# A change to a kernel

A Trainium2 kernel in raw Bass. Each change is traced through the code before it is run; then its result is given, and at the end why.

## The inputs

From the reference program:

~~~python
D_MODEL = 1024
BATCH = 1
SEQ = 256
DEPTH = 2
HEAD_DIM = 64
ROT_DIM = HEAD_DIM // 4
ROPE_THETA = 500000.0
EPS = 1e-6
Q_BLOCK = 128
A_HEADS = 4
IDX_HEADS = 8
IDX_DIM = 64
INDEX_TOPK = 256
B_HEADS = 4
MOBA_BLOCK = 256
MOBA_TOPK = 3
MOBA_Q_CHUNK = 16
C_HEADS = 4
C_VDIM = 2 * HEAD_DIM
D_FF = 2816
WIDTH_A = A_HEADS * HEAD_DIM
WIDTH_B = B_HEADS * HEAD_DIM
WIDTH_C = C_HEADS * C_VDIM
MIX_WIDTH = WIDTH_A + WIDTH_B + WIDTH_C
IN_SPLITS = (A_HEADS * HEAD_DIM, HEAD_DIM, HEAD_DIM, IDX_HEADS * IDX_DIM, IDX_DIM, IDX_HEADS,
             B_HEADS * HEAD_DIM, B_HEADS * HEAD_DIM, B_HEADS * HEAD_DIM,
             C_HEADS * 2 * HEAD_DIM, C_HEADS * 2 * HEAD_DIM, C_HEADS * C_VDIM,
             D_MODEL, D_MODEL, D_MODEL)
IN_WIDTH = sum(IN_SPLITS)
GDN_HEADS = 8
GDN_DK = 128
GDN_DV = 128
GDN_CONV = 4
CHUNK = 64
CNV_CH = 1024
CNV_K = 31
W_Q = GDN_HEADS * GDN_DK
W_K = GDN_HEADS * GDN_DK
W_V = GDN_HEADS * GDN_DV
W_Z = GDN_HEADS * GDN_DV
W_BETA = GDN_HEADS
def setup_inputs(seed=0):
    out = dict(first_inputs(seed))
    for name, value in second_inputs(seed + 1).items():
        if name != "x":
            out[name + "_2"] = value
    return out
def setup_inputs(seed=0):
    import zlib
    import numpy as np
    out = dict(_drawn_inputs(seed))
    spreads = {}
    factors = {'ffn1_norm_pre_2': 3.247,
     'ffn1_norm_post_2': 4.784,
     'mix_norm_post_2': 3.25,
     'gdn_norm_w_2': 11.846,
     'cnv_pw1_b_2': 4.087,
     'cnv_ln_g_2': 9.733,
     'cnv_ln_b_2': 4.214,
     'ffn2_norm_pre_2': 4.865,
     'ffn2_norm_post_2': 20.233,
     'cnv_b_o_2': 7.399}
    for name, (base, spread) in spreads.items():
        noise = np.random.default_rng([zlib.crc32(name.encode()), seed]).standard_normal(out[name].shape)
        drawn = base * np.exp(spread * noise) if base else spread * noise
        out[name] = __import__('jax').numpy.asarray(drawn.astype(out[name].dtype))
    for name, factor in factors.items():
        out[name] = (out[name] * factor).astype(out[name].dtype)
    return out
~~~

## The kernel

This version passes the check below. Parts that the changes do not touch are left out, as marked.

~~~python
import itertools
import math
from contextlib import ExitStack
import numpy as np
import concourse.bass as bass
from concourse import mybir
F32 = mybir.dt.float32
F32R = mybir.dt.float32r
I32 = mybir.dt.int32
ALU = mybir.AluOpType
ACT = mybir.ActivationFunctionType
AX = mybir.AxisListType
# ... lines 13 to 17 left out
LAYERS = 2
# ... lines 19 to 27 left out
SLOTS = 4
# ... lines 29 to 34 left out
PLAIN = 7
# ... lines 36 to 38 left out
PAIR_AT = (4 * PLAIN, 4 * PLAIN + PAIR_SLOTS + FRONT)
FFN_TILES = 4 * PLAIN + len(PAIRS) * PAIR_SLOTS + FB
# ... lines 41 to 66 left out
TILE_OF_LOAD = [i for i, loaded in enumerate(LOADED) if loaded]
# ... lines 68 to 89 left out
    def __init__(self, sem, plan, name, env, once=False):
        self.sem, self.names, self.env, self.count, self.once = sem, [], env, 0, once
# ... lines 92 to 98 left out
    def at(self, event, lay=None):
# ... lines 100 to 102 left out
        lay = 0 if self.once else self.env.lay if lay is None else lay
        return lay * len(self.plan) + self.plan.index(event) + 1
class Tiles:
# ... lines 106 to 111 left out
    def turn(self, i=0):
        return self.number(i) // SLOTS + 1
# ... lines 114 to 123 left out
def program(nc, a, out, plan):
    env = Env()
    counted = bool(plan)
    env.lay, env.missing = 0, []
    tracks = {}
    with ExitStack() as ctx:
        def sb(name, shape, dt=F32):
            return ctx.enter_context(nc.sbuf_tensor(name, [P] + shape, dt))[:]
        def sem(name):
            return ctx.enter_context(nc.semaphore(name))
# ... lines 134 to 152 left out
        hid = sb("hid", [24 * S])
# ... lines 154 to 165 left out
        levels, tmask = masks[:, 0:7 * P].rearrange("p (l n) -> p l n", l=7), masks[:, 7 * P:8 * P]
        cmask = masks[:, 0:S]
        with nc.sbuf_tensor("sum_lows", [P, 6 * BLOCK], F32R) as t_lows, nc.sbuf_tensor("sums_first", [P, 4 * S], F32R) as t_sf:
            lows, sums_first = t_lows[:], t_sf[:]
        W = sb("W", [WIDE])
        ss = sb("ss", [5])
        rs = sb("rs", [4])
        consts = sb("consts", [4])
        cols1 = sb("cols1", [KB, ROWS1])
        cols2 = sb("cols2", [KB, ROWS2])
        small = sb("small", [SMALL])
        small2 = sb("small2", [LAYERS])
        lam = sb("lam", [LAYERS])
        gd = sb("gd", [2, 8])
        PS = ctx.enter_context(nc.psum_tensor("PS", [P, 8, 512], F32))
        landed = [sem(f"weights_landed_{i}") for i in range(SLOTS)]
        used = sem("weight_parts_used")
        hi_ready = sem("weight_high_part_ready")
        lo = [sem(f"weight_low_part_ready_{i}") for i in range(SLOTS)]
        xt_done = sem("activations_transposed")
        xh_made = sem("activation_high_parts_made")
        xl_made = sem("activation_low_parts_made")
        xn_made = sem("normed_residual_made")
        x_upd = sem("residual_updated")
        passed = {e: sem(f"wait_passed_{e}") for e in ("sync", "vector", "tensor", "gpsimd", "scalar")}
        x_in = [sem(f"x_loaded_{q}") for q in range(QT)]
        gains_in = sem("gains_loaded")
        late_in = sem("positions_and_lambda_loaded")
        params_in = sem("params_loaded")
        params2_in = sem("second_params_loaded")
        post_in = sem("post_gains_loaded")
        ba_in = sem("beta_and_decay_weights_loaded")
        out_done = sem("output_written")
        pro_pe, pro_act, pro_dve, pro_pool = (track("setup_" + e, True) for e in ("products", "scalar", "vector", "pool"))
        names = ("norm", "mix", "soft")
        first = {n: [track(f"first_{n}_{e}") for e in ("products", "scalar", "vector", "pool")] for n in names}
        first["ffn"] = [track(f"first_ffn_{e}") for e in ("products", "scalar", "vector")]
        second = {n: [track(f"second_{n}_{e}") for e in ("products", "scalar", "vector", "pool")] for n in
                  ("norm", "mix", "delta", "conv")}
        second["ffn"] = [track(f"second_ffn_{e}") for e in ("products", "scalar", "vector")]
        blocks_in = {n: sem(f"weight_block_loaded_{n}") for n in ("b11", "b12", "b21", "b22")}
        def bc(ap, n):
            return ap.unsqueeze(1).to_broadcast([ap.shape[0], n, ap.shape[1]])
        def bcl(ap, n):
            return ap.unsqueeze(2).to_broadcast([ap.shape[0], ap.shape[1], n])
        def bank(b, at=0, to=512):
            return PS[:, b, at:to]
        def stage1(lay, i):
            return 3 * lay + i
        def stage2(lay, i):
            return 3 * LAYERS + 3 * lay + i
        def slot(s):
            return ring[:, s, :]
        def hold(e, who, s, value):
            e.wait_ge(s, value)
            e.sem_inc(passed[who], 1)
        block = ctx.enter_context(nc.Block())
        off = [0]
        def view(width):
            at = off[0]
            off[0] += width
            assert off[0] <= WIDE, off[0]
            return W[:, at:at + width]
        rows = post
# ... lines 230 to 279 left out
        def load_params2(q):
            ld = loader(q, params2_in)
            for l in range(LAYERS):
                r = R2 * l
                for at, key in ((G_F1, "ffn1_norm_pre_2"), (G_P1, "ffn1_norm_post_2"), (G_MX, "mix_norm_pre_2"),
                                (G_PM, "mix_norm_post_2"), (G_F2, "ffn2_norm_pre_2"), (G_P2, "ffn2_norm_post_2"),
                                (W_B, "cnv_dw_b_2"), (LN_G, "cnv_ln_g_2"), (LN_B, "cnv_ln_b_2"), (B_O, "cnv_b_o_2")):
                    ld(rows[r + at:r + at + 1, :], a[key][l:l + 1, :])
                ld(rows[r + B_A:r + B_A + 2, :], a["cnv_pw1_b_2"][l].rearrange("(r d) -> r d", d=D))
                ld(rows[r + W_DW:r + W_DW + TAPS, :], a["cnv_dw_w_2"][l])
                ld(rows[r + W_CV:r + W_CV + 3 * CTAPS, :], a["gdn_conv_w_2"][l].rearrange("t (s d) -> (t s) d", d=D))
                ld(srow[l:l + 1, :], a["gdn_norm_w_2"][l:l + 1, :])
        N_PARAM2 = 16 * LAYERS * 14
        def load_parts(sp, t, parts):
            if t.load() >= SLOTS:
                before = TILE_OF_LOAD[t.load() - SLOTS]
                hold(sp, "sync", lo[before % SLOTS], before // SLOTS + 2)
# ... lines 297 to 317 left out
        def load_ffn(sp, t, ff, tag, lay, gate, up, down, mixer, before, between):
# ... lines 319 to 323 left out
            def pair_block(p, name, product):
                track_, tag_, lay_, p_ = before or (None,) * 4 if p == 0 else (ff, tag, lay, p - 1)
# ... lines 326 to 331 left out
            for c in range(PLAIN):
# ... lines 333 to 338 left out
                if c == 2:
                    between()
# ... lines 341 to 349 left out
            sp.dma_start(post, a[key][lay].unsqueeze(0).to_broadcast([P, D])).then_inc(post_in, 16)
        def load_ba(sp, lay):
            w = kmajor(a["mix_w_in_2"][lay])[:, :, M_BETA:M_BETA + 16]
            sp.dma_start(ba_in_tile.rearrange("p (k n) -> p k n", k=KB), w).then_inc(ba_in, 16)
        def load_step(sp, t, w, name, c, n):
            if name == "SA":
                for m in range(4):
                    dst = slot(t.load_slot())[:, 0:2 * n].rearrange("p (k n) -> p k n", k=2)
                    ks = slice(2 * m, 2 * m + 2)
                    load_parts(sp, t, [(dst[:, :, 0:SA_FRONT], w[:, ks, QA:QA + SA_FRONT]),
                                       (dst[:, :, SA_FRONT:n], w[:, ks, KI:KI + SA_BACK])])
            elif name == "VB":
                for m in range(4):
                    load_tile(sp, t, w[:, 2 * m:2 * m + 2, c:c + n])
            else:
                for m in range(KB * n // SLOT):
                    ks = SLOT // n
                    load_tile(sp, t, w[:, ks * m:ks * m + ks, c:c + n])
        @block.sync
        def _(sp):
            load_x(sp, 0)
            before = None
            for lay in range(LAYERS):
                t = Tiles(lay * T1)
                for half in range(2):
                    if half == 1:
                        w = kmajor(a["w_in"][lay])
                        for name, c, n in MIX1_TILES:
                            load_step(sp, t, w, name, c, n)
                        for key, blocks in (("w_branch", (2, 3, 0, 1, 4, 5, 6, 7)), ("w_out", range(KB))):
                            for c in blocks:
                                load_tile(sp, t, a[key][lay][c * P:(c + 1) * P, :])
                    def between(last=lay == LAYERS - 1 and half == 1):
                        if last:
                            load_params2(sp)
                    load_ffn(sp, t, first["ffn"], f"f{half}", lay, kmajor(a["ffn_w_gate"][lay, half]),
                             kmajor(a["ffn_w_up"][lay, half]), a["ffn_w_down"][lay, half],
                             (first["mix"], lay) if half == 1 else None, before, between)
                    before = (first["ffn"], f"f{half}", lay, 1)
                assert t.k == T1
            for lay in range(LAYERS):
                t = Tiles(lay * T2 + LAYERS * T1)
                for half in range(2):
                    if half == 1:
                        w = kmajor(a["mix_w_in_2"][lay])
                        for n_, (name, c, n) in enumerate(MIX2_TILES):
                            load_step(sp, t, w, name, c, n)
                            if name == "QKV0":
                                load_post(sp, stage2(lay, 1), lay, "mix_norm_post_2")
                        for key in ("gdn_w_o_2", "cnv_w_o_2", "mix_w_out_2"):
                            for c in range(KB):
                                load_tile(sp, t, a[key][lay][c * P:(c + 1) * P, :])
                    w = kmajor(a[f"ffn{half + 1}_w_in_2"][lay])
                    def between(lay=lay, half=half):
                        load_post(sp, stage2(lay, 2 * half), lay, f"ffn{half + 1}_norm_post_2")
                        if half == 0:
                            load_ba(sp, lay)
                    load_ffn(sp, t, second["ffn"], f"f{half}", lay, w[:, :, 0:DFF], w[:, :, DFF:2 * DFF],
                             a[f"ffn{half + 1}_w_out_2"][lay], (second["mix"], lay) if half == 1 else None, before, between)
                    before = (second["ffn"], f"f{half}", lay, 1)
                assert t.k == T2
            ov = out.rearrange("a (t p) d -> p (a t) d", p=P)
            for b in range(4):
                q, h = b // 2, slice(b % 2 * HALF, b % 2 * HALF + HALF)
                sp.wait_ge(x_upd, 4 * 3 * LAYERS * BLOCKS + (1 + b))
                sp.dma_start(ov[:, q, h], x[:, q, h]).then_inc(out_done, 16)
            sp.wait_ge(out_done, 16 * 4)
        off[0] = 0
        ybuf = view(2 * QT * 512).rearrange("p (i t n) -> p i t n", i=2, t=QT)
        va = view(QT * HD).rearrange("p (t n) -> p t n", t=QT)
# ... lines 420 to 461 left out
        half = [slice(b * HD, (b + 1) * HD) for b in range(2)]
# ... lines 463 to 497 left out
        def low_ready(pe, t, i=0):
            pe.wait_ge(lo[t.slot(i)], t.turn(i) + 1)
# ... lines 500 to 516 left out
        def low_sum(e, t, n, half=None):
# ... lines 518 to 529 left out
        def hidb(j, n=1):
            return hid[:, j * S:(j + n) * S]
# ... lines 532 to 553 left out
        def pe_down(pe, t, b0, tiles, rhs, ready, sig, middle=None, halves=False):
# ... lines 555 to 562 left out
            last = 2 if halves else 0
            for c in range(tiles - last):
# ... lines 565 to 585 left out
        def pe_down_tok(pe, t, tiles, lhs, ready, sig, by_half=False, between=lambda: None, inner=lambda: None,
                        before=lambda c: None):
# ... lines 588 to 599 left out
            for c in range(tiles - AHEAD):
                before(c)
# ... lines 602 to 606 left out
            for q in range(1 if by_half else QT):
                for i in range(AHEAD):
# ... lines 609 to 612 left out
                    elif i == AHEAD - 1:
                        between()
# ... lines 615 to 654 left out
        def pe_ffn(pe, t, ff, s, tag, first_at, by_half=False, between=lambda: None, down_at=None, inner=lambda: None):
            def turn(c):
                for q in range(QT):
                    pe.wait_ge(ff[2].sem, ff[2].at(f"{tag}.h{c}.{q}"))
                if c:
                    pe.wait_ge(ff[2].sem, ff[2].at(f"{tag}.hl{TURN_ORDER[TURN_ORDER.index(c) - 1]}"))
                for j in range(2):
                    for q in range(QT):
                        o = j * S + q * P
                        ins = nc.tensor.transpose(bank(4, o, o + P), act2[:, c % 2, q, j * P:(j + 1) * P], ident[:])
                ins.then_inc(ff[0].sem, ff[0].did(f"{tag}.ht{c}"))
# ... lines 666 to 669 left out
                        pe.wait_ge(xl_made, 16 * s + 8 * q + k + 1)
                    w = [z[:, t.slot(i), kk * HALF:(kk + 1) * HALF] for z in (wh, wl)]
                    one, ins = three(bank(GU_BANKS[c % 3][q]), xblk(k, q * P, (q + 1) * P), w, k == 0, k == KB - 1)
                    if kk == 0 and frees:
                        one.then_inc(used, 1)
                    if k == KB - 1:
                        ins.then_inc(ff[0].sem, ff[0].did(f"{tag}.gu{c}.{q}"))
            def plain(c):
                for kp in range(4):
                    low_ready(pe, t)
                    for kk in range(2):
                        k = 2 * kp + kk
                        w = [z[:, t.slot(), kk * HALF:(kk + 1) * HALF] for z in (wh, wl)]
                        for q in range(QT):
                            one, ins = three(bank(GU_BANKS[c % 3][q]), xblk(k, q * P, (q + 1) * P), w, k == 0, k == KB - 1)
                            if kk == 0 and q == 0:
                                one.then_inc(used, 1)
                            if k == KB - 1:
                                ins.then_inc(ff[0].sem, ff[0].did(f"{tag}.gu{c}.{q}"))
                    t.k += 1
                    if kp == 1:
                        turn(c - 1)
            def x_part(k0, q):
                return lambda k: xblk(k0 + k, q * P, (q + 1) * P)
            def sum_part(i, q):
                return lambda k: (sums_h[i][:, k, q * P:(q + 1) * P], sums_l[i][:, k, q * P:(q + 1) * P])
            def two_chunks(p):
                product = lambda n, part, start=False: pe_sum_product(pe, t, ff, tag, p, n, part, start)
                product("M1", x_part(0, 0), True)
                if p == 0:
                    pe.wait_ge(ff[2].sem, ff[2].at(f"{tag}.sl1"))
                product("M5", sum_part(1, 1), True)
                if p == 0:
                    turn(PLAIN - 1)
                pe.wait_ge(ff[1].sem, ff[1].at(f"{tag}.m1s.{p}"))
                product("M6", sum_part(0, 0))
                pe.wait_ge(ff[1].sem, ff[1].at(f"{tag}.m5s.{p}"))
                product("M3", sum_part(1, 0))
                pe.wait_ge(ff[1].sem, ff[1].at(f"{tag}.u2s.{p}"))
                product("M7", sum_part(0, 1))
                product("M2", x_part(4, 0), True)
                pe.wait_ge(ff[2].sem, ff[2].at(f"{tag}.c22.{p}"))
                product("M4", x_part(4, 1))
                t.k += PAIR_SLOTS
            for q in range(QT):
                for kp in range(4):
                    if q == 0:
                        low_ready(pe, t, kp)
                    gate_up(0, kp, q, kp, (kp == 0) if q == 0 else (kp > 0))
                    if q == 0 and kp == first_at:
                        pe_xt_ffn(pe, s, 1)
            t.k += 4
            for c in range(1, PLAIN):
                plain(c)
            two_chunks(0)
            def hblk(c, q):
                at = slice(c * S + q * P, c * S + (q + 1) * P)
                return hh[:, at], hl[:, at]
            def before(c):
                if c == FRONT:
                    two_chunks(1)
            def ready(c):
                for at, (one, other) in zip((0, FRONT), PAIRS):
                    if c == at + 1:
                        turn(other)
                    elif c == at + 2:
                        turn(one)
                if c % 2 == 0:
                    pe.wait_ge(ff[2].sem, ff[2].at(f"{tag}.hl{c // 2}"))
                if down_at is not None:
                    down_at(c)
            pe_down_tok(pe, t, FB, hblk, ready, (ff[0], tag + ".dn"), by_half, between, inner, before)
        def pe_mix1(pe, t, tr, so, s, lay):
# ... lines 743 to 753 left out
            def gate(between=lambda: None):
# ... lines 755 to 760 left out
                for m in range(2):
# ... lines 762 to 769 left out
                    if m == 0:
                        between()
                ins.then_inc(so[0].sem, so[0].did(f"gate{k}"))
            def turn(name):
                c = TURNED.index(name)
                if name != "QI":
                    pe.wait_ge(tr[2].sem, tr[2].at("y." + name))
                if name in ("SA", "QI"):
                    pe.wait_ge(tr[1].sem, tr[1].at("cp.KI" if name == "SA" else "cp.QI"))
                if c:
                    pe.wait_ge(tr[1].sem, tr[1].at("hd." + TURNED[c - 1]))
                for i in range(4):
                    for q in range(QT):
                        o = i % 2 * S + q * P
                        ins = nc.tensor.transpose(bank(4 + i // 2, o, o + P), ybuf[:, c % 2, q, i * P:(i + 1) * P], ident[:])
                ins.then_inc(tr[0].sem, tr[0].did("t." + name))
# ... lines 786 to 798 left out
            def after(name, m):
                if (name, m) == ("QI", 2):
                    turn("SA")
                elif (name, m) == ("VB", 2):
                    turn("QI")
# ... lines 804 to 807 left out
                elif (name, m) == ("QC", 2):
                    turn("BB")
                elif (name, m) == ("KC", 0):
                    index(4)
                elif (name, m) == ("KC", 2):
                    turn("QC")
# ... lines 814 to 852 left out
            for j in range(len(UNITS) + 2):
# ... lines 854 to 867 left out
                if j == 0:
                    gate(lambda: turn("KC"))
# ... lines 870 to 941 left out
        m2 = second["mix"]
# ... lines 943 to 1017 left out
        def pe_delta(pe, t):
# ... lines 1019 to 1033 left out
            def turn(l, c, src):
                for h in range(4):
                    for r in half:
                        ins = mm(PS[r, 3 + 2 * c, h * HD:(h + 1) * HD], src[c][r, h, :], ident[r, r], start=True, stop=True)
                did(ins, f"{g}.tr{l}.{c}")
            for g in range(2):
# ... lines 1040 to 1080 left out
                for c in range(QT):
# ... lines 1082 to 1085 left out
                    turn(0, c, Uc)
                fill()
                for l in range(1, 6):
                    for c in range(QT):
# ... lines 1090 to 1100 left out
                        if l > 1:
                            turn(l - 1, c, Tc)
# ... lines 1103 to 1114 left out
                for c in range(QT):
# ... lines 1116 to 1120 left out
                    turn(5, c, Tc)
# ... lines 1122 to 1190 left out
        def _(pe):
            pe.sem_inc(used, AHEAD)
            pe_setup(pe)
            for lay in range(LAYERS):
# ... lines 1195 to 1197 left out
                pe_ffn(pe, t, first["ffn"], s, "f0", 1, inner=lambda: pe_xt(
                    pe, s + 1, 0, sqt, lambda h: pe.wait_ge(xn_made, 4 * env.lay + 1 + h)))
                pe_mix1(pe, t, first["mix"], first["soft"], s + 1, lay)
                pe_ffn(pe, t, first["ffn"], s + 2, "f1", 1, False, lambda: pe_xt_ffn(pe, s + 3, 0),
# ... lines 1202 to 1232 left out
        def act_root(e, tr, lay, made, tag, col, n=1, bias=None):
# ... lines 1234 to 1242 left out
        def act_post(e, tr, lay, tag, q, made, scale=1.0):
# ... lines 1244 to 1263 left out
        def act_mix_in(e, t, tr, s, gain, post=None):
            lay = env.lay
            def stats(q):
                e.wait_ge(x_upd, 4 * s + 2 * q + 2)
                act_sum(e, tr, f"mix.ss{q}", q, x[:, q, :], sqt[:, q, :], D ** -0.5)
                act_root(e, tr, lay, f"mix.ss{q}", f"mix.{q}", q)
# ... lines 1270 to 1279 left out
            else:
# ... lines 1281 to 1287 left out
                e.wait_ge(tr[1].sem, tr[1].at("mix.1.rstd"))
# ... lines 1289 to 1291 left out
        def act_ffn(e, t, ff, tr, s, tag, gain, post=None, midway=lambda: None, more=1, chunk=lambda c: None,
# ... lines 1293 to 1321 left out
            high(e, t, 1)
            act_root(e, tr, env.lay, f"{tag}.ss1", tag, 0, QT)
            tables(SILU_TANH)
            high(e, t, 1)
            def silu(c):
                for q in range(QT):
                    e.wait_ge(ff[0].sem, ff[0].at(f"{tag}.gu{c}.{q}"))
                    if c == 0:
                        e.wait_ge(tr[1].sem, tr[1].at(f"{tag}.rstd"))
                    silu_of(c, q, bank(GU_BANKS[c % 3][q], 0, CHUNK))
            def silu_of(c, q, src):
                if c >= 2:
                    e.wait_ge(ff[0].sem, ff[0].at(f"{tag}.ht{c - 2}"))
                act_(act2[:, c % 2, q, :], src, ACT.Silu, scale=rs[:, q:q + 1]).then_inc(ff[1].sem, ff[1].did(f"{tag}.g{c}.{q}"))
            def turned(c):
                e.wait_ge(ff[0].sem, ff[0].at(f"{tag}.ht{c}"))
                act_(hh[:, 2 * c * S:(2 * c + 2) * S], bank(4), ACT.Copy).then_inc(
                    ff[1].sem, ff[1].did(f"{tag}.hh{c}"))
            def kept(dst, n, name, p):
                e.wait_ge(ff[0].sem, ff[0].at(f"{tag}.{n}.{p}"))
                act_(dst, bank(SUM_BANKS[n]), ACT.Copy).then_inc(ff[1].sem, ff[1].did(f"{tag}.{name}.{p}"))
            def sums_high():
                e.wait_ge(ff[2].sem, ff[2].at(f"{tag}.S4"))
                for i in range(2):
                    act_(sums_h[i], sq[:, 4 * i:4 * i + 4, :], ACT.Copy).then_inc(ff[1].sem, ff[1].did(f"{tag}.sh{i}"))
            hi = lambda p, n: high_sum(e, t, ff, s, tag, p, n)
            def two_chunks(p, c, d):
                if p == 0:
                    silu(c - 1)
                kept(m1s, "M1", "m1s", p)
                hi(p, "M3")
                kept(m5s, "M5", "m5s", p)
                if p == 0:
                    turned(c - 1)
                hi(p, "M7")
                kept(u2s, "M6", "u2s", p)
                hi(p, "M2")
                hi(p, "M4")
                t.k += PAIR_SLOTS
                e.wait_ge(ff[2].sem, ff[2].at(f"{tag}.c12.{p}"))
                silu_of(d, 0, bank(7, 0, CHUNK))
                high(e, t, 1)
                e.wait_ge(ff[2].sem, ff[2].at(f"{tag}.c22.{p}"))
                silu_of(d, 1, m5s[:, 0:CHUNK])
                high(e, t, 1)
                e.wait_ge(ff[2].sem, ff[2].at(f"{tag}.c11.{p}"))
                silu_of(c, 0, bank(5, 0, CHUNK))
                high(e, t, 1)
                e.wait_ge(ff[0].sem, ff[0].at(f"{tag}.M4.{p}"))
                silu_of(c, 1, bank(6, 0, CHUNK))
                high(e, t, 1)
                turned(d)
                high(e, t, 1)
                turned(c)
            silu(0)
            high(e, t, 3)
            turned(0)
            chunk(1)
            high(e, t, 2)
            for c in range(2, PLAIN - 1):
                silu(c - 1)
                high(e, t, 2)
                turned(c - 1)
                chunk(c)
                if c == 4:
                    sums_high()
                high(e, t, 2)
            silu(PLAIN - 2)
            high(e, t, 1)
            hi(0, "M1")
            turned(PLAIN - 2)
# ... lines 1393 to 1395 left out
            for c in range(PLAIN - 1, CHUNKS + 1):
# ... lines 1397 to 1407 left out
        def act_mix1(e, t, tr, so):
# ... lines 1409 to 1465 left out
            for name, before, j in (("QC", "BB", 2), ("KC", "QC", 4)):
                high(e, t, 1)
                root(before)
# ... lines 1469 to 1472 left out
                take(before)
# ... lines 1474 to 1761 left out
        def _(e):
# ... lines 1763 to 1786 left out
            for lay in range(LAYERS):
                env.lay = lay
                t = Tiles(lay * T1, t.k - T1 if lay else 0, PART_WIDTHS)
                tr = first["norm"]
                s = stage1(lay, 0)
                g1 = cols1[:, :, 3 * lay:3 * lay + 3]
                act_ffn(e, t, first["ffn"], tr, s, "f0", lambda k: g1[:, k, 0:1], None, decays if lay == 0 else lambda: None,
                        1, angles if lay == 0 else lambda c: None)
                act_mix_in(e, t, tr, s + 1, lambda k: g1[:, k, 1:2])
                act_mix1(e, t, first["mix"], first["soft"])
                act_ffn(e, t, first["ffn"], tr, s + 2, "f1", lambda k: g1[:, k, 2:3], None,
# ... lines 1798 to 1801 left out
            for lay in range(LAYERS):
# ... lines 1803 to 1806 left out
                tr, ff, mx = second["norm"], second["ffn"], second["mix"]
# ... lines 1808 to 1826 left out
        def dve_scale(e, tr, q):
            e.wait_ge(tr[1].sem, tr[1].at(f"mix.{q}.rstd"))
# ... lines 1829 to 1844 left out
        def dve_post(e, tr, tag, loaded, lay, by_half=False):
# ... lines 1846 to 1852 left out
            def added(q):
                e.wait_ge(tr[1].sem, tr[1].at(f"{tag}.{q}.rstd", lay))
                for b in (2 * q, 2 * q + 1):
                    e.wait_ge(tr[2].sem, tr[2].at(f"{tag}.s{b}", lay))
                    v_.scalar_tensor_tensor(tok(x, b), bank(b), rs[:, 2 + q:3 + q], tok(x, b), ALU.mult,
                                            ALU.add).then_inc(x_upd, 1)
            return gained, added
        def dve_residual(e, track_, made, lay):
            def added(q):
                for b in (2 * q, 2 * q + 1):
                    e.wait_ge(track_.sem, track_.at(f"{made}.{b}", lay))
                    v_.scalar_tensor_tensor(tok(x, b), bank(b), 0.5, tok(x, b), ALU.mult, ALU.add).then_inc(x_upd, 1)
# ... lines 1865 to 1885 left out
        def dve_ffn(e, t, ff, tr, s, tag, gain, update=None, midway=lambda: None, chunk=lambda c: None):
# ... lines 1887 to 1920 left out
            def turned(c):
                e.wait_ge(ff[1].sem, ff[1].at(f"{tag}.hh{c}"))
                at = slice(2 * c * S, (2 * c + 2) * S)
                v_.tensor_tensor(hl[:, at], bank(4), hh[:, at], ALU.subtract).then_inc(
                    ff[2].sem, ff[2].did(f"{tag}.hl{c}"))
# ... lines 1926 to 1928 left out
            def sums0():
                e.wait_ge(tr[1].sem, tr[1].at(f"{tag}.ss1"))
                v_.tensor_tensor(sq, xh, xl, ALU.add).then_inc(ff[2].sem, ff[2].did(f"{tag}.S0"))
            def sums1():
                own("S0")
                v_.tensor_tensor(sq[:, back, q1], sq[:, front, q1], sq[:, back, q1], ALU.add).then_inc(
# ... lines 1935 to 1953 left out
                    ff[2].sem, ff[2].did(f"{tag}.{n.upper()}.{p}"))
            def block1(p):
                e.wait_ge(blocks_in["b11"], blocks_landed(s, p))
                e.wait_ge(blocks_in["b12"], blocks_landed(s, p))
                block(p, "t1", "b12", "b11")
            def block2(p):
                e.wait_ge(blocks_in["b22"], blocks_landed(s, p))
                own(f"T1.{p}")
                block(p, "t2", "b22", "t1")
            def block3(p):
                own(f"T2.{p}")
                block(p, "t3", "b22", "b12")
            def block4(p):
                e.wait_ge(blocks_in["b21"], blocks_landed(s, p))
                if p == 0:
                    own("sl1")
                else:
                    e.wait_ge(ff[0].sem, ff[0].at(f"{tag}.M4.{p - 1}"))
                block(p, "t4", "b21", "t2")
            def low_whole(p, n, unread):
                own(f"{unread}.{p}")
                low_sum(e, t, n).then_inc(lo[t.slot(SUM_OF[n])], 1)
            def low_behind(n, half):
                low_sum(e, t, n, half).then_inc(lo[t.slot(SUM_OF[n] + half)], 1)
            def summed(p, dst, a_, b_, product, copy, name):
                e.wait_ge(ff[0].sem, ff[0].at(f"{tag}.{product}.{p}"))
                e.wait_ge(ff[1].sem, ff[1].at(f"{tag}.{copy}.{p}"))
                v_.tensor_tensor(dst, a_, b_, ALU.add).then_inc(ff[2].sem, ff[2].did(f"{tag}.{name}.{p}"))
            def two_chunks(p, c, d):
                low_behind("M6", 0)
                low_behind("M6", 1)
                if p == 0:
                    gated(c - 1)
                low_whole(p, "M3", "T3")
                if p == 0:
                    turned(c - 1)
                low_whole(p, "M7", "T3")
                low_behind("M2", 0)
                low_behind("M2", 1)
                summed(p, bank(7), bank(7), u2s, "M3", "u2s", "c12")
                low_whole(p, "M4", "T4")
                summed(p, m5s, bank(6), m5s, "M7", "m5s", "c22")
                t.k += PAIR_SLOTS
                gated_of(d, 0, bank(7, CHUNK, 2 * CHUNK))
                low(e, t, 1)
                own(f"c22.{p}")
                gated_of(d, 1, m5s[:, CHUNK:2 * CHUNK])
                summed(p, bank(5), bank(5), m1s, "M2", "m1s", "c11")
                low(e, t, 1)
                own(f"c11.{p}")
                gated_of(c, 0, bank(5, CHUNK, 2 * CHUNK))
                low(e, t, 1)
                gated_of(c, 1, bank(6, CHUNK, 2 * CHUNK))
                low(e, t, 1)
                turned(d)
                low(e, t, 1)
                turned(c)
            beside = {1: (sums0, lambda: None), 2: (sums1, sums3), 3: (sums2, sums4),
                      4: (lambda: sums_low(0), lambda: sums_low(1)), 5: (lambda: block1(0), lambda: block2(0))}
            for c in range(1, PLAIN - 1):
                gated(c - 1)
                low(e, t, 3 if c == 1 else 2)
                turned(c - 1)
                beside[c][0]()
                chunk(c)
                low(e, t, 1)
                beside[c][1]()
                low(e, t, 1)
            gated(PLAIN - 2)
            low(e, t, 1)
            low_whole(0, "M1", "T1")
            turned(PLAIN - 2)
            low_whole(0, "M5", "T2")
            block3(0)
            block4(0)
            two_chunks(0, *PAIRS[0])
            for c in range(PLAIN - 1, CHUNKS + 1):
                chunk(c)
            low(e, t, 1)
            block1(1)
            low(e, t, 2)
            block2(1)
            low(e, t, 1)
            block3(1)
            low(e, t, 2)
            block4(1)
            low(e, t, 3)
            low_whole(1, "M1", "T1")
            low_whole(1, "M5", "T2")
            two_chunks(1, *PAIRS[1])
            midway()
            low(e, t, FB - FRONT - 5)
        def dve_index(e, tr, j):
            q, hs = INDEX_HEADS[j]
            nk = P * (q + 1)
            e.wait_ge(tr[1].sem, tr[1].at(f"relu{j}"))
            for i, h in enumerate(hs):
                src = bank(6 + j % 2, i * nk, (i + 1) * nk)
                name = f"acc{j}" if h == hs[-1] else f"acc{j}.{h}"
                if h == 0:
                    ins = v_.tensor_scalar(isc[q], src, wi[:, q, 0:1], None, ALU.mult)
                else:
                    ins = v_.scalar_tensor_tensor(isc[q], src, wi[:, q, h:h + 1], isc[q], ALU.mult, ALU.add)
                step(e, tr, ins, name)
            if j in (1, 5):
                v_.tensor_tensor(isc[q], isc[q], cmask[:, S - nk:S], ALU.add).then_inc(tr[2].sem, tr[2].did(f"isc{q}"))
                hold(e, "vector", tr[2].sem, tr[2].at(f"isc{q}"))
        def dve_topk(e, tr, q, r):
# ... lines 2062 to 2068 left out
            if r == TOPK // 8 - 1:
# ... lines 2070 to 2072 left out
                step(e, tr, v_.tensor_tensor(ibias[q], ibias[q], cmask[:, S - nk:S], ALU.add), f"ibias{q}")
        def dve_mix1(e, tr, so, lay):
            def squares(name):
                n, c = NORMED[name], TURNED.index(name) % 2
                e.wait_ge(tr[1].sem, tr[1].at("sq." + name))
                v_.tensor_reduce(head_ss[:, c, 0:QT * n // HD], sqh(c, n).rearrange("p t (h d) -> p (t h) d", d=HD), AX.X,
                                 ALU.add).then_inc(tr[2].sem, tr[2].did("ss." + name))
# ... lines 2080 to 2113 left out
            def rotated(name):
# ... lines 2115 to 2119 left out
                for h0, h1 in ((0, 5), (6, 7)) if name == "SA" else ((0, 8),):
                    z = y[:, :, h0:h1, 0:16]
                    ins = v_.tensor_tensor(z, z, by_sin[:, :, h0:h1, :], ALU.add)
# ... lines 2123 to 2144 left out
            for j, (gr, q) in enumerate(UNITS):
# ... lines 2146 to 2149 left out
                for c in range(2):
                    src = bank((6 if j == 0 else 4) + c, 0, 2 * nk).rearrange("p (i n) -> p i n", i=2)
                    ins = v_.scalar_tensor_tensor(z[:, 2 * c:2 * c + 2, :], src, HD ** -0.5, bc(mask, 2), ALU.mult, ALU.add)
# ... lines 2153 to 2184 left out
            for b in range(4):
                e.wait_ge(tr[0].sem, tr[0].at(f"yb.{b}"))
                v_.scalar_tensor_tensor(blk2(merged, b), hidb(8 + 2 * b, 2), 1.0, bank(4 + b), ALU.add, ALU.mult).then_inc(
                    tr[2].sem, tr[2].did(f"mb{b}"))
            dve_parts(e, so, ol, oT1, oh, "oh", "ol", (2, 3))
            def gate(n, h0, b0, b):
                e.wait_ge(tr[0].sem, tr[0].at(f"y{n}.{b}"))
                step(e, tr, v_.scalar_tensor_tensor(bank(b0 + b), hidb(h0 + 2 * b, 2), 1.0, bank(b0 + b), ALU.add, ALU.mult),
                     f"g{n}{b}")
            for b in range(4):
                gate("a", 0, 0, b)
                v_.tensor_tensor(blk2(merged, b), blk2(merged, b), bank(b), ALU.add).then_inc(tr[2].sem, tr[2].did(f"ma{b}"))
            for b in range(4):
# ... lines 2198 to 2201 left out
                v_.tensor_tensor(bank(4 + b), bank(4 + b), blk2(merged, b), ALU.add).then_inc(tr[2].sem, tr[2].did(f"mc{b}"))
# ... lines 2203 to 2216 left out
        def dve_angles(e, c):
# ... lines 2218 to 2223 left out
            if c == 3:
# ... lines 2225 to 2228 left out
                step(e, pr, v_.tensor_scalar(red, ang, 1.0 / TWO_PI, magic, ALU.mult, ALU.add), "turns0")
                step(e, pr, v_.tensor_scalar(red, red, magic, None, ALU.subtract), "turns")
            elif c == 4:
                for i, part in enumerate((c1, c2, c3)):
                    step(e, pr, v_.scalar_tensor_tensor(ang, red, -part, ang, ALU.mult, ALU.add), f"red{i}")
            elif c == 5:
                step(e, pr, v_.tensor_scalar(red, ang, lim, -lim, ALU.min, ALU.max), "redsin")
                step(e, pr, v_.scalar_tensor_tensor(ang, red, -1.0, red, ALU.mult, ALU.max), "absang")
                step(e, pr, v_.tensor_scalar(red2, ang, -1.0, math.pi / 2, ALU.mult, ALU.add), "angles")
            elif c == 6:
# ... lines 2239 to 2241 left out
                v_.tensor_reduce(lsum.rearrange("p (l a) -> p l a", l=LAYERS), lp, AX.X, ALU.add).then_inc(
                    pro_dve.sem, pro_dve.did("lsum"))
        def dve_lambda(e):
# ... lines 2245 to 2247 left out
            for l in range(LAYERS):
                step(e, pr, v_.tensor_tensor(lam[:, l:l + 1], l2[:, l, 0:1], l2[:, l, 1:2], ALU.subtract), f"lam{l}")
                step(e, pr, v_.tensor_scalar(lam[:, l:l + 1], lam[:, l:l + 1], lam_init[l], None, ALU.add), f"lami{l}")
# ... lines 2251 to 2265 left out
        def dve_conv(e, n0, n1):
            for n in range(n0, min(n1, 2 * TAPS * 4)):
# ... lines 2268 to 2272 left out
                if tap == 0:
# ... lines 2274 to 2276 left out
                    ins = v_.tensor_scalar(part, src, w, env.g2[:, b, W_B:W_B + 1], ALU.mult, ALU.add)
                else:
                    e.wait_ge(cv[2].sem, cv[2].at(f"cv.{hf}.{tap - 1}.{b4}"))
                    ins = v_.scalar_tensor_tensor(conv[:, b, :] if tap == TAPS - 1 else part, src, w, part, ALU.mult, ALU.add)
# ... lines 2281 to 2287 left out
        def dve_mix2(e, lay):
# ... lines 2289 to 2293 left out
            def gated(num):
                e.wait_ge(m2[1].sem, m2[1].at(f"gth.{num}.3"))
                step(e, m2, v_.tensor_scalar(gth, gth, 1.0, 0.5, ALU.add, ALU.mult), f"sg{num}")
                e.wait_ge(m2[0].sem, m2[0].at(f"p.GLU_A{num}"))
                for b in range(4):
                    did(v_.scalar_tensor_tensor(glu[:, 4 * num + b, TAPS - 1:], bank(b // 2, b % 2 * S, (b % 2 + 1) * S),
                                                env.g2[:, 4 * num + b, B_A:B_A + 1], gth[:, b, :], ALU.add,
                                                ALU.mult), f"glu.{num}.{b}")
            def short(n, b0s=(0, 2)):
                e.wait_ge(m2[1].sem, m2[1].at(f"cp.QKV{n}"))
                for b0 in b0s:
                    for tap in range(CTAPS):
                        for b in (b0, b0 + 1):
# ... lines 2307 to 2314 left out
                            else:
                                e.wait_ge(m2[2].sem, m2[2].at(f"q.{n}.{tap - 1}.{b}"))
                                ins = v_.scalar_tensor_tensor(heads[:, 4 * n + b, :] if tap == CTAPS - 1 else part, src, w,
                                                              part, ALU.mult, ALU.add)
# ... lines 2319 to 2326 left out
            step(e, m2, v_.tensor_scalar(ab[AROWS, 0, :], PS[AROWS, 4, 0:S], gd[AROWS, 1, lay:lay + 1], None, ALU.add), "cp.A")
            did(v_.scalar_tensor_tensor(lg[AROWS, 0, :], ab[AROWS, 0, :], -1.0, ab[AROWS, 0, :], ALU.mult, ALU.max), "absa")
            e.wait_ge(m2[1].sem, m2[1].at("cp.BETA"))
            did(v_.tensor_scalar(ab[0:8, 1, :], ab[0:8, 1, :], 1.0, 0.5, ALU.add, ALU.mult), "beta")
            e.wait_ge(m2[1].sem, m2[1].at("sp.ln"))
            step(e, m2, v_.scalar_tensor_tensor(lg[AROWS, 2, :], ab[AROWS, 0, :], 0.0, lg[AROWS, 1, :], ALU.max, ALU.add), "softplus")
            step(e, m2, v_.tensor_scalar(lg[AROWS, 2, :], lg[AROWS, 2, :], gd[AROWS, 0, lay:lay + 1], None, ALU.mult), "decay")
            for c in range(QT):
                did(v_.tensor_tensor_scan(lg[AROWS, 3, c * P:(c + 1) * P], ones[AROWS, :], lg[AROWS, 2, c * P:(c + 1) * P],
                                          0.0, ALU.mult, ALU.add), f"gsum{c}")
# ... lines 2337 to 2391 left out
            for b in range(4):
# ... lines 2393 to 2395 left out
                step(e, m2, v_.scalar_tensor_tensor(bank(b), hidb(2 * b, 2), 1.0, bank(b), ALU.add, ALU.mult), f"ga{b}")
                e.wait_ge(m2[1].sem, m2[1].at(f"bo{2 * b + 1}"))
                did(v_.tensor_tensor(blk2(merged, b), bank(b), sqp(b), ALU.add), f"ma{b}")
            for b in range(4):
                e.wait_ge(m2[0].sem, m2[0].at(f"yb.{b}"))
                step(e, m2, v_.scalar_tensor_tensor(bank(4 + b), hidb(KB + 2 * b, 2), 1.0, bank(4 + b), ALU.add, ALU.mult), f"gb{b}")
# ... lines 2402 to 2404 left out
                did(v_.tensor_tensor(bank(4 + b), bank(4 + b), blk2(merged, b), ALU.add), f"mb{b}")
            low_merged(e, m2, 3)
        def dve_delta(e, taps):
# ... lines 2408 to 2412 left out
            def both_squares(i):
                e.wait_ge(dl[1].sem, dl[1].at(f"osq{i}"))
                did(tt(sqp(i), sqp(i), blk2(heads, i), ALU.add), f"oq{i}")
            for g in range(2):
                hs = slice(4 * g, 4 * g + 4)
                for c in range(QT):
                    wp(f"{g}.gb.{c}")
                    did(tt(DU["gbm", c], four(2 + 2 * c), bc(tmask, 4), ALU.add), f"{g}.gbm.{c}")
# ... lines 2421 to 2453 left out
                for l in range(1, 7):
                    if (g, l) == (1, 6):
                        for i in range(4):
                            e.wait_ge(cv[2].sem, cv[2].at(f"cv.0.{TAPS - 1}.{i}"))
                        v_.tensor_tensor(lnsq[2], blk2(conv, 0), blk2(conv, 1), ALU.add).then_inc(cv[2].sem, cv[2].did("mean.0"))
                        e.wait_ge(cv[2].sem, cv[2].at("mean.0"))
                        v_.tensor_tensor(lnsq[2][:, 0:S], lnsq[2][:, 0:S], lnsq[2][:, S:2 * S], ALU.add).then_inc(
# ... lines 2461 to 2475 left out
                else:
                    e.wait_ge(cv[2].sem, cv[2].at(f"cv.1.{TAPS - 1}.3"))
                    v_.tensor_tensor(lnsq[3], blk2(conv, 2), blk2(conv, 3), ALU.add).then_inc(cv[2].sem, cv[2].did("mean.all"))
# ... lines 2479 to 2487 left out
            for i in (0, 2):
                e.wait_ge(cv[1].sem, cv[1].at(f"ln.sq{i + 1}"))
                v_.tensor_tensor(lnsq[i], lnsq[i], lnsq[i + 1], ALU.add).then_inc(cv[2].sem, cv[2].did(f"sq.{i}"))
            e.wait_ge(cv[2].sem, cv[2].at("sq.2"))
            v_.tensor_tensor(lnsq[0], lnsq[0], lnsq[2], ALU.add).then_inc(cv[2].sem, cv[2].did("sq.all"))
# ... lines 2493 to 2495 left out
        def _(e):
# ... lines 2497 to 2504 left out
            for lay in range(LAYERS):
                env.lay = lay
                tr, ff, mx = first["norm"], first["ffn"], first["mix"]
# ... lines 2508 to 2515 left out
                dve_mix1(e, mx, first["soft"], lay)
# ... lines 2517 to 2520 left out
            for lay in range(LAYERS):
                env.lay = lay
                tr, ff, mx = second["norm"], second["ffn"], second["mix"]
# ... lines 2524 to 2553 left out
                    nc.gpsimd.tensor_tensor(alc[c], atc[c], bc(levels[:, l, 0:HD], 4), ALU.mult).then_inc(
                        dl[3].sem, dl[3].did(f"{g}.al{l}.{c}"))
            for g in range(2):
                low(e, t, 4 - 2 * g, nc.gpsimd)
                masked(g, 0)
                low(e, t, 1, nc.gpsimd)
                masked(g, 1)
                low(e, t, 1, nc.gpsimd)
                for l in range(2, 6):
                    masked(g, l)
                    if l <= 4 - g:
                        low(e, t, 1, nc.gpsimd)
                low(e, t, 3 if g == 0 else 6, nc.gpsimd)
            low(e, t, 3 * KB - AHEAD + 4, nc.gpsimd)
        @block.gpsimd
        def _(e):
            p_ = nc.gpsimd
            T = pro_pool
            n = [0]
            def ok(ins, name=None):
                name = name or f"s{n[0]}"
                n[0] += 1
                ins.then_inc(T.sem, T.did(name))
                e.wait_ge(T.sem, T.at(name))
            def fill(buf, pattern, base, mult, op, value, name=None):
                ok(p_.affine_select(out=buf, in_=buf, compare_op=op, fill=value, base=base, pattern=pattern,
                                    channel_multiplier=mult), name)
            ok(p_.memset(ident[:], 0.0))
            fill(ident[:], [[-1, P]], 0, 1, ALU.not_equal, 1.0, "ident")
            ok(p_.memset(ones[:], 1.0), "ones")
            ok(p_.memset(cmask[:], 0.0))
            fill(cmask[:, P:S], [[-1, P]], 0, 1, ALU.is_ge, NEG, "cmask")
            for lay in range(LAYERS):
                env.lay = lay
                t = Tiles(lay * T1, 0, PART_WIDTHS)
                if lay:
                    low(e, t, 2, nc.gpsimd)
                t.k = FFN_TILES
                low(e, t, T1 - 2 * FFN_TILES + 2, nc.gpsimd)
            e.wait_ge(first["mix"][2].sem, first["mix"][2].at("mc3"))
            ok(p_.memset(tmask[:], 0.0))
            fill(tmask[:], [[1, P]], 0, -1, ALU.is_ge, NEG)
            ok(p_.memset(levels[:], 0.0))
            for l in range(6):
                w = 1 << l
                v = levels[:, l, :].rearrange("p (i y) -> p i y", y=2 * w)[:, :, w:2 * w]
                ok(p_.memset(v, 1.0))
                fill(v, [[-2 * w, P // (2 * w)], [0, w]], 0, 1, ALU.is_ge, 0.0)
                fill(v, [[2 * w, P // (2 * w)], [0, w]], w - 1, -1, ALU.is_ge, 0.0)
            ok(p_.tensor_copy(levels[half[1], 0:6, 0:HD], levels[half[1], 0:6, half[1]]))
            for r in half:
                ok(p_.tensor_copy(identc[r], ident[r, r]))
            e.wait_ge(pro_pe.sem, pro_pe.at("cols2.0"))
            for c in range(QT):
                ok(p_.memset(DU["U", c][half[1], :, half[0]], 0.0), "masks" if c == 1 else None)
            for lay in range(LAYERS):
                env.lay = lay
                pool_mix2(e, Tiles(lay * T2 + LAYERS * T1))
            env.lay = 0
    assert not (counted and env.missing), env.missing[0][1]
    return {n: t.names for n, t in tracks.items()}
BLOCKS = 2
def kernel(**inputs):
    import concourse.bacc as bacc
    from concourse.bass_utils import run_bass_kernel_spmd
    def build(plan):
        nc = bacc.Bacc("TRN2", target_bir_lowering=False, num_devices=1)
        args = {k: nc.dram_tensor(f"in_{k}_dram", v.shape, mybir.dt.from_np(v.dtype), kind="ExternalInput").ap()
                for k, v in arrays.items()}
        out = nc.dram_tensor("out_0_dram", (1, S, D), F32, kind="ExternalOutput").ap()
        return nc, program(nc, args, out, plan)
    arrays = {k: np.ascontiguousarray(v) for k, v in inputs.items()}
# ... lines 2626 to 2629 left out
~~~

## The check

Each version is built for the chip and then run in the instruction-level simulator with its race detector on. The run must end, and the outputs must be finite and agree with the reference within bounds. A version can fail by a data race, a semaphore race, a deadlock, NaN or inf, wrong values, a read of memory that it has not written, or a refusal by the build. The simulator fills memory that was never written with NaN and refuses most reads of bytes that still belong to an earlier tile.

## Change 1, to the kernel above

~~~diff
--- before.py
+++ after.py
@@ -195,6 +195,7 @@
         params2_in = sem("second_params_loaded")
         post_in = sem("post_gains_loaded")
         ba_in = sem("beta_and_decay_weights_loaded")
+        acc_in = sem("acc_in")
         out_done = sem("output_written")
         pro_pe, pro_act, pro_dve, pro_pool = (track("setup_" + e, True) for e in ("products", "scalar", "vector", "pool"))
         names = ("norm", "mix", "soft")
@@ -2583,6 +2584,8 @@
             ok(p_.memset(ones[:], 1.0), "ones")
             ok(p_.memset(cmask[:], 0.0))
             fill(cmask[:, P:S], [[-1, P]], 0, 1, ALU.is_ge, NEG, "cmask")
+            e.dma_start(hid[:, 0:2048], hid[:, 2048:4096], accum_op=ALU.add).then_inc(acc_in, 16)
+            e.wait_ge(acc_in, 16)
             for lay in range(LAYERS):
                 env.lay = lay
                 t = Tiles(lay * T1, 0, PART_WIDTHS)
~~~

### Trace

1. Hunk 1 adds a semaphore `acc_in`, allocated among the others just before `out_done`. Hunk 2 adds, on the gpsimd queue after the `cmask` fill and before the layer loop, an accumulating DMA with destination `hid[:, 0:2048]` and source `hid[:, 2048:4096]`, incrementing `acc_in` by 16, then `e.wait_ge(acc_in, 16)`. Buffer touched: `hid`, F32.

2. Shapes. `hid = sb("hid", [24 * S])` with S = 256 gives 6144 fp32 columns per partition. Columns 0:2048 and 2048:4096 both lie inside and do not overlap. Each side is 128 partitions by 8192 bytes. Bounds are fine.

3. Legality. The issuing engine is gpsimd. The Trainium skill, "DMA: Bandwidth & Descriptors", ties per-element accumulate during DMA to SWDGE (GpSimd) only, and no cast is asked for, since both sides are F32. SBUF to SBUF is an ordinary DMA route. Each destination element is named once. No legality fault is visible.

4. Semaphore. `acc_in` starts at 0, has one increment of 16 and one wait for 16, on one queue. It is a fresh name. The printed semaphore list is below the 256 on the core, of which some are reserved, by rough count: about 45 named ones plus the tracks (4 setup, 15 first, 19 second). The skill requires waiting for multiples of 16 on a dedicated semaphore, which holds. No second increment can meet the wait.

5. Who writes `hid[:, 0:4096]` before this DMA? On the gpsimd queue the earlier instructions are memsets and affine selects on `ident`, `ones`, `cmask`. `cmask` is `masks[:, 0:S]`, a different tensor. None of them writes `hid`. The DMA has no wait in front of it beyond the `ok` waits on `pro_pool`, which track only gpsimd's own instructions.

6. Could another engine have filled `hid` by then? The printed views of `hid` are `hidb(j, n)` and uses in the gate products, such as `hidb(8 + 2 * b, 2)` in `dve_mix1`, i.e. columns 2048 onward for that use. Those come after the first feed-forward. `hh` and `hl` are declared in omitted lines; FB blocks of S columns may share `hid` or be elsewhere. Whatever they alias, `act_ffn` and `dve_ffn` write them only after loads, setup and norm. Setup lines that might stage something in `hid` (positions, rows) are left out. If such a write exists, nothing orders it with the gpsimd DMA, because no `wait_ge` on another engine's semaphore stands before the new lines.

7. First trip by hand: gpsimd does the `ident` memset and fill, `ones`, the `cmask` memset and fill, then the DMA reads `hid[:, 2048:4096]` and `hid[:, 0:2048]`. At that moment both are as allocated. The simulator fills never-written memory with NaN, and the check names a read of memory that was not written as a failure. Accumulation reads source and destination alike, so both halves are unwritten reads.

8. Is this read caught as such, or does it go on as NaN, or is a race found? If it goes on as NaN, the result NaN + NaN lands in `hid[:, 0:2048]`. Later writers of `hid` overwrite it before reading, if the original is correct, so the NaN itself need not reach an output. Two reports then seem likely: the unwritten read at DMA execution, and a race with the other engines' accesses to `hid`.

9. Are those later accesses ordered after the DMA? Gpsimd waits for `acc_in`, but no other engine waits for it. Other engines wait on `pro_pool` events such as "ones" and "cmask", both incremented before the DMA. The later gpsimd work, `low(e, t, T1 - 2 * FFN_TILES + 2, nc.gpsimd)`, increments `lo[...]`, and its consumers are ordered after it. In layer 0 that is called with `t.k = FFN_TILES`, so it belongs to the mixer's tiles. Accesses to `hid` during the first FFN ("f0") have no edge from the DMA. Mixer gate writes, in columns from 0 upward, come after matmuls whose low parts gpsimd made, so they follow the DMA. So a race exists if `hid` is used in setup or f0; if `hh`/`hl` or staging views are carved from it, the race is certain by structure. The name `hid` and 24 blocks next to an FFN of 22 blocks (2816 / 128) suggest exactly such use, yet the deciding lines are omitted.

10. Weighing. The DMA executes early, after a handful of gpsimd instructions, on bytes no printed line has written. That is certain on the printed schedule and is met when the DMA runs. A race with f0 writers would be found at those later accesses, or when either is flagged first. The NaN verdict is weaker. The forecast is a failure, most likely by the read of unwritten memory, with a data race over `hid` as the close alternative.

Verdict before the run: it reads memory that it has not written, or goes out of bounds (chance of passing: 4 in 100).

### Result

The version read memory that it had not written, or went out of bounds.

~~~text
RuntimeError: Attempt to read data for sbuf tensor hid (id: 19) accessed memory that's uninitialized
~~~

## Trying a fix

Step 7 found it: the message's `hid` (id 19) is the tensor the accumulating `e.dma_start` reads, unwritten in both 2048-column halves. Repair: write columns 0:4096 first, and complete the sum before signalling `ident`, which likely orders the later `hid` users step 9 feared.

~~~diff
--- before.py
+++ after.py
@@ -2580,4 +2580,7 @@
                 ok(p_.affine_select(out=buf, in_=buf, compare_op=op, fill=value, base=base, pattern=pattern,
                                     channel_multiplier=mult), name)
+            ok(p_.memset(hid[:, 0:4096], 0.0))
+            e.dma_start(hid[:, 0:2048], hid[:, 2048:4096], accum_op=ALU.add).then_inc(acc_in, 16)
+            e.wait_ge(acc_in, 16)
             ok(p_.memset(ident[:], 0.0))
             fill(ident[:], [[-1, P]], 0, 1, ALU.not_equal, 1.0, "ident")
@@ -2585,6 +2588,4 @@
             ok(p_.memset(cmask[:], 0.0))
             fill(cmask[:, P:S], [[-1, P]], 0, 1, ALU.is_ge, NEG, "cmask")
-            e.dma_start(hid[:, 0:2048], hid[:, 2048:4096], accum_op=ALU.add).then_inc(acc_in, 16)
-            e.wait_ge(acc_in, 16)
             for lay in range(LAYERS):
                 env.lay = lay
~~~

The memset writes both halves and `ok` waits for it, so the DMA reads zeros. `acc_in` reaches 16 before `ident` is signalled; the transposes that feed the products need `ident`, so writers of `hid` that depend on products follow the DMA. No space or semaphore is added. The remaining risk is a left-out setup write or load into `hid` that does not wait for `ident`, which would race; that seems unlikely. Chance of passing: 80 in 100.

The patched version passed the check.

The run confirms that writing `hid[:, 0:4096]` first ends the unwritten read and that the detector found no race with the sum moved ahead of `ident`; nothing was run on a chip. This cures the fault, though the sum now adds zeros, and the `ident`, `ones` and `cmask` setup now starts only after it. The memset without the move was not run, so the run does not show that the move was needed. "unwritten in both 2048-column halves" goes beyond the message, which names no half. That `ident` orders later users of `hid` remains a guess at left-out lines.

## Why change 1 failed

The deciding rule is the checker's initialised-memory rule, given by the check and the message. The Trainium skill, "DMA: Bandwidth & Descriptors", says that an accumulate also reads its destination, so either half could trip it. Before the change no such early read existed, and `hid` held results of later work.

Whether a chip would be harmed is unclear (not run). Stale bytes would be summed into `hid[:, 0:2048]`, harmless only if the DMA finishes before the first writers of those columns, and they overwrite the sums before anything reads them. Other engines have no wait on `acc_in`, and the first writers of `hid` are in left-out lines, so their order against the DMA cannot be settled.

The trace in hindsight. The forecast was right. Step 7 decided it, with step 5. Step 4 is false in "about 45 named ones": the printed list, with `acc_in`, the 4 `blocks_in` and QT = 2, gives 34; with 38 tracks that is 72, still below the 256 on the core, of which some are reserved. The first result settles step 6's doubt only so far: at least part of the bytes read was unwritten when the DMA ran. Step 9's race rests on left-out lines and a guess from the name `hid`. It stays open for the DMA's place in the change, since the patched version moved the DMA ahead of `ident` and showed no race there.

To carry over. For an added accumulating DMA, check that its source and its destination each hold written data, either a kernel input or the work of an instruction ordered before the DMA, since the accumulate reads both.
